# A change to a kernel

A Trainium2 kernel in raw Bass for eight cores. Each change is traced through the code before it is run; then its result is given, and at the end why.

## The inputs

From the reference program:

~~~python
D_MODEL = 1024
BATCH = 4
SEQ = 4096
DEPTH = 1
HEAD_DIM = 64
HEADS_PER_GROUP = D_MODEL // 128
ATT_GROUPS = ((128, 1), (512, 4), (2048, 16))
N_ATT_GROUPS = len(ATT_GROUPS)
N_ATT_HEADS = N_ATT_GROUPS * HEADS_PER_GROUP
ATT_WIDTH = N_ATT_HEADS * HEAD_DIM
ATT_OUT_WIDTH = HEADS_PER_GROUP * HEAD_DIM
ROT_DIM = HEAD_DIM // 4
ROPE_THETA = 500000.0
Q_BLOCK = 128
POOL_WINDOWS = (2, 4, 8, 16)
POOL_GROUPS = len(POOL_WINDOWS)
POOL_GROUP_WIDTH = D_MODEL // 8
POOL_WIDTH = POOL_GROUPS * POOL_GROUP_WIDTH
IN_WIDTH = 3 * ATT_WIDTH + POOL_WIDTH + 2 * D_MODEL
D_FF = -(-8 * D_MODEL // (3 * 256)) * 256
NORM_EPS = 1e-6
kernel_name = "hybrid_dilated_attn_pool_gated_block"
def setup_inputs(seed: int = 0) -> dict:
    key = jax.random.key(seed)
    ks = jax.random.split(key, 16)
    f32 = jnp.float32
    def dense(k, shape, fan_in):
        return jax.random.normal(k, shape, f32) * (fan_in ** -0.5)
    def gain(k, shape):
        return jnp.ones(shape, f32) + 0.02 * jax.random.normal(k, shape, f32)
    return {
        "x": jax.random.normal(ks[0], (BATCH, SEQ, D_MODEL), f32),
        "norm_mix": gain(ks[1], (DEPTH, D_MODEL)),
        "w_in": dense(ks[2], (DEPTH, D_MODEL, IN_WIDTH), D_MODEL),
        "w_pool_group": dense(ks[3], (DEPTH, POOL_GROUPS, POOL_GROUP_WIDTH, POOL_GROUP_WIDTH), POOL_GROUP_WIDTH),
        "pool_scale": gain(ks[4], (DEPTH, POOL_WIDTH)),
        "w_att_branch": dense(ks[5], (DEPTH, ATT_OUT_WIDTH, D_MODEL), ATT_OUT_WIDTH),
        "w_pool_branch": dense(ks[6], (DEPTH, POOL_WIDTH, D_MODEL), POOL_WIDTH),
        "w_out": dense(ks[7], (DEPTH, D_MODEL, D_MODEL), D_MODEL),
        "norm_ffn": gain(ks[8], (DEPTH, D_MODEL)),
        "w_ffn_gate": dense(ks[9], (DEPTH, D_MODEL, D_FF), D_MODEL),
        "w_ffn_up": dense(ks[10], (DEPTH, D_MODEL, D_FF), D_MODEL),
        "w_ffn_down": dense(ks[11], (DEPTH, D_FF, D_MODEL), D_FF),
        "norm_final": gain(ks[12], (D_MODEL,)),
    }
~~~

## The kernel

This version passes the check below. Parts that the changes do not touch are left out, as marked.

~~~python
import numpy as np
import concourse.bass as bass
import concourse.mybir as mybir
from concourse.bass_utils import run_bass_kernel_spmd
from contextlib import ExitStack
from dataclasses import dataclass, field
F32 = mybir.dt.float32
BF16 = mybir.dt.bfloat16
ALU = mybir.AluOpType
AF = mybir.ActivationFunctionType
D = 1024
S = 4096
NT = 2048
DFF = 2816
NJ = 22
EPS = 1e-6
GROUPS = ((128, 1), (512, 4), (2048, 16))
NBLK = (17, 20, 32)
BASE = 16512
UT_H, UT_O, ATT = 0, 8192, 16384
CST, MSK, ONE = 20480, 20608, 21120
A0 = 21248
QK_OFF = (A0, A0 + 3744, A0 + 7968)
V_OFF = (A0 + 2112, A0 + 6048, A0 + 11040)
ACC = A0 + 14112
WP = A0 + 18208
PT = A0 + 21280
RP, RPS, RT1, RT2 = A0 + 22816, A0 + 23584, A0 + 24352, A0 + 24736
TABO = A0 + 25120
NTMP = A0 + 28864
WP2 = A0 + 29888
POOLT = (WP2, A0 + 2048, A0 + 1024, A0)
MERGED, HT4, HT5 = A0 + 3744, A0 + 11936, A0 + 18208
SIG, M12, RING = ACC, ACC + 2048, (TABO, TABO + 2208)
WO = (A0 + 3072, A0 + 24352, A0 + 26656, A0 + 28864, A0 + 29376, A0 + 30912, A0 + 31424, MSK)
ACTT, RS2 = 8192, 19456
FT, SQ2 = ACC, A0
WGU = (TABO, A0 + 3744, A0 + 5792)
WD = (A0 + 7840, A0 + 28192)
SIL = A0 + 10656
OST = (A0 + 27168, A0 + 27680, A0 + 2048, A0 + 2560)
LQK = (4224, 4608, 6144)
TOFF = (0, 2112, 4416)
PIECES = ((2048, 512), (2560, 512), (3072, 512), (3584, 512), (1536, 512), (1024, 512), (512, 512), (0, 512))
LAG, TURN = 15, 5
ADDS = dict(
    one=dict(one=1), vones=dict(vones=1),
    sqa=dict(sq_a=1), sqd=dict(sq_d=1), norm=dict(filled=1, root=2, u=8),
    qk=dict(filled=1, out_a=1), va=dict(filled=1, out_a=1), vd=dict(filled=1, out_d=1),
    gather=dict(rin=32, rps=80), turn=dict(rt=3), back=dict(rout=16, rope=32),
    scores=dict(scored=1, exp=1, masked=1), wsum=dict(summed=1), acc=dict(acc=1), div=dict(den=3, att=2),
    zhalo=dict(filled=1, out_a=4), z=dict(filled=1, out_a=1), zedge=dict(zedge=1), poolmm=dict(filled=1, out_a=1),
    pool=dict(pool=0), gate=dict(filled=1), tanh=dict(out_a=1), yp=dict(filled=1, out_d=1),
    light=dict(branched=1, gm=2), branches=dict(branched=2, gm=3),
    ht=dict(htin=64), zw=dict(zw=16),
    out=dict(outd=1, ht=1), sumsq=dict(sq2a=1), addsq=dict(sq2d=1), mean=dict(stat=1), root2=dict(root2=2),
    ft=dict(ft=1), gu=dict(fg=1, fu=1, sil=1, actt=1), down=dict(downd=1, ht=1), sq7=dict(sq7=1),
    mean2=dict(stat=1), fin=dict(fin=1), hg=dict(hg=1), hgmul=dict(hgm=1))
EMPTIED = dict(norm=("root", 1), qk=("out_a", 0), va=("out_a", 0), vd=("out_d", 0), scores=("exp", 0), acc=("acc", 0),
               zhalo=("out_a", 0), z=("out_a", 0), poolmm=("out_a", 0), tanh=("out_a", 0), yp=("out_d", 0),
               light=("gm", 1), yA=("gm", 2), yP=("gm", 1), out=("ht", 0), root2=("root2", 1), down=("ht", 0),
               sil=("sil", 0), actt=("actt", 0))
# ... lines 63 to 78 left out
class Plan:
    def __init__(self):
        self.order, self.count = [], dict.fromkeys((s for a in ADDS.values() for s in a), 0)
# ... lines 82 to 85 left out
        self.n_item, self.since, self.need, self.even = 0, 0, 1, None
# ... lines 87 to 101 left out
    def put(self, kind, banks=(), **kw):
        it = Item(kind, banks=tuple(banks), **kw)
        it.held = tuple(self.stood[b] for b in it.banks if self.stood[b] is not None)
        for sem, k in ADDS.get(kind, {}).items():
            self.count[sem] += k
        it.at = {**self.count, **self.marks}
        for b in it.banks:
            self.stood[b] = (kind, it)
        self.order.append(it)
        return it
    def emptied_by(self, it, kind, by):
        for b in it.banks:
            if self.stood[b] is not None and self.stood[b][1] is it:
                self.stood[b] = (kind, by)
    def take(self):
        b = 8 - self.nbanks + self.nbank % self.nbanks if self.nbanks > 2 else 4 + self.nbank % 2
        self.nbank += 1
        return (b,)
    def tile(self, u, typ, m, part="own", src=None):
        return lambda: self.put("qk", self.take(), u=u, c=typ, m=m, part=part, src=self.source(src))
    def vtile(self, u, blocks, src=None, on_act=False):
        def emit():
            on_dve = u < 2 and not on_act
            it = self.put("vd" if on_dve else "va", self.take(), u=u, ref=blocks, src=self.source(src))
            self.marks["v_d" if on_dve else "v_a", u] = self.count["out_d" if on_dve else "out_a"]
            return it
        return emit
    def side_by_side(self, items):
        for item in items:
            self.run(item)
        items = self.order[-len(items):]
        for it in items:
            it.side = items
    def source(self, src):
        return self.normed[src] if isinstance(src, int) else src
    def halo(self, u, m=0, src=None):
        return self.tile(u, 1, m, "halo", src)
    def unit_items(self, u):
        items = [self.tile(u, typ, m) for typ in range(2) for m in range(4)]
        items += [self.halo(u, m) for m in range(4 if u % 3 == 2 else 1)]
        blocks = v_blocks(u % 3)
        return items + [self.vtile(u, blocks[b:b + 4]) for b in range(0, len(blocks), 4)], len(items)
    def pair_mode(self, on):
        self.nbanks, self.nbank = 2 if on else 4, 0
    def finish_due(self):
        if self.due and self.norm_q:
            self.put_div()
        self.due = False
    def put_div(self):
        sp, c = self.norm_q.pop(0)
        self.put("div", u=sp, c=c)
    def scores(self, u, s, k=0):
        it = self.put("scores", (0, 1) if k == 0 else (6, 7), u=u, m=s, k=k, c=self.nstep % 3)
        self.nstep += 1
        self.pend.append(it)
    def weighted(self):
        sc = self.pend.pop(0)
        s = sc.m
        self.put("wsum", () if s % 2 else (2, 3), u=sc.u, m=s, ref=sc)
        if s % 2:
            acc = self.put("acc", u=sc.u, m=s // 2)
            self.stood[2] = self.stood[3] = ("acc", acc)
            if sc.u % 3 == 2 and s == 7:
                self.norm_q += [(sc.u // 3, c) for c in range(4)]
    def do_step(self):
        self.finish_due()
        if self.nbanks == 2:
            while self.pend:
                self.weighted()
            for k in range(2):
                self.scores(*self.steps.pop(0), k)
            self.since, self.need = 0, 3
        else:
            if len(self.pend) > 1:
                self.weighted()
            u, s = self.steps.pop(0)
            self.scores(u, s)
            self.since, self.need = 0, 1 + s % 2 if self.even is None else self.even
        self.due = True
    def turn(self):
        _, u, j = self.turns.pop(0)
        self.put("turn", u=u, m=j)
        if j == 3:
            self.put("back", u=u)
    def finish_turns(self):
        while self.turns:
            self.turn()
    def run(self, item, u_done=None):
        it = item()
        self.n_item += 1
        if u_done is not None:
            self.to_gather.append(u_done)
        if self.to_gather and not self.turns:
            v = self.to_gather.pop(0)
            self.put("gather", u=v)
            self.turns += [(self.n_item + TURN + (j if v else 0), v, j) for j in range(4)]
            self.ready[v] = self.n_item + (LAG if v else 14)
        while self.turns and self.turns[0][0] <= self.n_item:
            self.turn()
        self.since += 1
        if self.since == 2:
            self.finish_due()
        if self.since >= self.need and self.steps:
            r = self.ready[self.steps[0][0]]
            if r is not None and r <= self.n_item:
                if self.steps[0] == (0, 0):
                    self.pair_mode(True)
                self.do_step()
        return it
    def retire(self, u):
        while self.steps and self.steps[0][0] <= u:
            self.do_step()
        while self.pend and self.pend[0].u <= u:
            self.weighted()
    def squares(self, i, c0=0, c1=8, half=-1):
        out = []
        for c in range(c0, c1):
            on_dve = c % 2 if half >= 0 else False
            out.append(self.put("sqd" if on_dve else "sqa", m=i, c=c, k=half))
        return out
    def norm(self, i, sq, half=-1):
        self.normed[i] = self.put("norm", self.take(), m=i, k=half, ref=sq, after=self.normed[i - 2] if i > 1 else None)
        if i == 5:
            self.marks["u5"] = self.count["u"]
        return self.normed[i]
    def front(self):
# ... lines 228 to 238 left out
        def half_items(h, src):
            return [self.tile(0, typ, h, "half", src) for typ in range(2)] + [self.vtile(0, b0[2 * h:2 * h + 2], src)]
        def of(u, m):
            return [self.tile(u, 0, m, src=m), self.tile(u, 1, m, src=m),
                    self.vtile(u, b0[4 * m:4 * m + 4] if u == 0 else b1[m:16:4], m, u == 0)]
        def squares(i):
            sq[i] = self.squares(i)
        def norm(i):
            self.norm(i, sq[i])
            if i < 4:
                for k in range(2):
                    self.put("x", m=i + 3, k=k)
# ... lines 251 to 281 left out
        self.put("tab", u=1)
        self.run(a[2])
        self.run(a[5])
        norm(4)
        squares(5)
        self.side_by_side(b[0:2] + b[3:5])
        self.run(self.halo(0, 0, 4), 0)
        for k in range(2):
            self.put("x", m=7, k=k)
        self.run(b[2])
        self.run(b[5])
        norm(5)
        self.run(self.vtile(0, b0[16:17], 4, True))
        squares(6)
        self.run(self.halo(1, 0, 4), 1)
        self.run(self.vtile(1, b1[16:20], 4, True))
        self.pair_mode(False)
        far = [self.tile(2, typ, m) for typ in range(2) for m in range(4)]
        far += [self.halo(2, m, 7 - m) for m in (3, 2)]
        far += [self.vtile(2, b2[k:k + 4]) for k in range(0, 16, 4)]
        far += [self.halo(2, m, 7 - m) for m in (1, 0)]
# ... lines 303 to 322 left out
            if u + 3 < 12:
                self.put("wp", u=u + 3)
            if u == 9:
                for gz in range(3):
                    self.put("zw", c=gz)
            if u == 10:
                self.put("zw", c=3)
                self.put("wpg")
    def pooled(self, z):
        while any(p.m == z.m for p in self.b1_pend):
            self.pool_mm()
        k = z.c + 2 + (2 if z.m == 0 else 0)
        self.count["pool"] += k
        p = self.put("pool", c=z.c, m=z.m, n=k, ref=z, after=self.pre_at.get(z.m))
        self.b1_pend.append(p)
        self.pooled_at[z.c, z.m] = p
    def pool_mm(self):
        p = self.b1_pend.pop(0)
        self.pre_at[p.m] = self.put("poolmm", self.take(), c=p.c, m=p.m, ref=p)
        self.marks["poolt"] = self.count["out_a"]
    def z_item(self, gz, tg):
        def emit():
            if len(self.b1_pend) > 2:
                self.pool_mm()
            it = self.put("z", self.take(), c=gz, m=tg, after=self.edge_at.get(gz))
            if tg < 3:
                self.edge_at[gz] = self.put("zedge", c=gz, m=tg, ref=it)
            self.late.append(it)
            return it
        return emit
    def tanh(self, g):
        self.tanh_at[g.m, g.k] = self.put("tanh", m=g.m, k=g.k, ref=g)
        self.emptied_by(g, "tanh", self.tanh_at[g.m, g.k])
    def gate_item(self, n, held=None):
        def emit():
            g = self.put("gate", self.take(), m=n // 2, k=n % 2)
            if held is None:
                self.tanh(g)
            else:
                held.append(g)
            return g
        return emit
    def yp_item(self, it, bank=None):
        def emit():
            self.yp_at[it] = self.put("yp", (bank,) if bank else self.take(), m=it)
        return emit
    def merge_front(self):
        self.retire(8)
        items, nqk = self.unit_items(11)
        for item in items[8:12] + items[16:20]:
            self.run(item)
        self.finish_turns()
        self.pair_mode(False)
        self.put("zhalo", self.take())
        self.late, self.b1_pend, self.pooled_at, self.pre_at = [], [], {}, {}
        late = self.late
        self.put("gates", c=0)
        self.put("ab", c=0)
        self.put("pb", c=0)
        own, vown = items[0:8], items[12:16]
        for item in own[0:4]:
            self.run(item)
        self.retire(9)
        z = [self.z_item(gz, tg) for gz in (3, 2, 1, 0) for tg in range(4)]
        self.later = []
        g = self.g = [self.gate_item(n, self.later if 8 <= n < 12 else None) for n in range(16)]
        mix = [x_ for k in range(4) for x_ in (own[4 + k], z[k])] + [x_ for k in range(4) for x_ in (vown[k], z[4 + k])]
        mix += [x_ for k in range(4) for x_ in (g[k], z[8 + k])] + [x_ for k in range(3) for x_ in (z[12 + k], g[4 + k])]
        mix += [z[15]]
        self.even = 3
        for k, item in enumerate(mix):
            prev = late.pop(0) if late else None
            done = self.run(item, 11 if item is own[7] else None)
            if item is vown[3]:
                self.wp_last = done
            if prev:
                self.pooled(prev)
            if k == 18:
                self.finish_turns()
                self.put("gates", c=1)
                self.put("ab", c=1)
                self.put("pb", c=1)
            if self.steps and self.steps[0][0] == 11:
                self.even = 0
        left = [g[7]]
        while late:
            self.run(left.pop(0))
            self.pooled(late.pop(0))
        while self.b1_pend or self.steps:
            if self.steps:
                self.do_step()
            if self.b1_pend:
                self.pool_mm()
            if left:
                left.pop(0)()
        self.put("gates", c=2)
        while self.pend:
            self.weighted()
        for it in range(4):
            self.yp_item(it)()
        self.put("pb", c=2)
    def gates(self, it):
        s = it % 2
        gs = [self.put("gate", (4 * s + k,), m=it, k=k) for k in range(2)]
        for g in gs:
            self.tanh(g)
    def branches(self, it):
        s = it % 2
        b = self.branch_at[it] = self.put("branches", (4 * s + 2, 4 * s + 3), m=it)
        self.stood[4 * s + 2], self.stood[4 * s + 3] = ("yA", b), ("yP", b)
# ... lines 433 to 438 left out
        for it in range(32):
# ... lines 440 to 475 left out
    def sumsq(self, c, m, n, k, end=7):
        self.put("sumsq", c=c, m=m, n=n, k=k, ref=self.ht_at[c, m], after=self.sqf_at[c % 2] if c else None)
        if c:
            add = self.sqf_at[c % 2] = self.put("addsq", c=c, m=m, n=n, k=k, part="end" if c == end else "",
                                                after=self.sqo_at[k])
            if c == end:
                self.summed_at = add
# ... lines 483 to 486 left out
        for tg in range(4):
# ... lines 488 to 504 left out
    def mean(self, k, bank):
        self.stat_at = self.sqo_at[k] = self.put("mean", (bank,), k=k, src=self.summed_at)
    def root2(self, k):
        m = self.stat[k] if self.stat else self.stat_at
        self.root_at[k] = self.put("root2", k=k, ref=m, after=self.ft_at[k])
        self.emptied_by(m, "root2", self.root_at[k])
    def put_ft(self, m, c):
        self.ft_at[m % 2] = self.put("ft", m=m, c=c, ref=self.root_at[m % 2])
    stat = None
    def norm_parts(self, tg0):
        self.stat = [None, None]
        def squares(tg, c):
            for x_ in (c, c + 1):
                self.sumsq(x_, tg0 + tg, 512, tg)
        def sums(tg):
            self.mean(tg, 4 + tg)
            self.stat[tg] = self.stat_at
        return [x_ for tg in range(2) for x_ in [lambda tg=tg, c=c: squares(tg, c) for c in range(0, 8, 2)]
                + [lambda tg=tg: sums(tg)]]
# ... lines 524 to 556 left out
        for tg in range(2):
# ... lines 558 to 561 left out
        def fin():
            dc, t0, n, r = fin_q.pop(0)
            self.fin_at[r.k] = self.put("fin", c=dc, m=t0, n=n, ref=r, k=fk[0])
            fk[0] += 1
        def roots(pi, t0, n):
            m = self.sqo_at[0] = self.put("mean2", (pi % 2,), k=pi, n=n, src=self.summed_at)
            r = self.put("root2", k=pi % 2, n=n, ref=m, src=self.fin_at[pi % 2])
            self.emptied_by(m, "root2", r)
            if pi < 3:
                fin_q.extend((dc, t0, n, r) for dc in range(8))
            return r
# ... lines 573 to 594 left out
    def __init__(self, eng):
        self.eng, self.met = eng, {}
    def wait_ge(self, sem, value):
        if value > self.met.get(id(sem), 0):
            self.met[id(sem)] = value
            self.eng.wait_ge(sem, value)
def held_value(held):
    kind, it = held
    sem, early = EMPTIED[kind]
    return sem, it.at[sem] - early
class Memory:
    def __init__(self, nc, es):
        self.nc, self.es, self.nview = nc, es, 0
        def dram(name, shape, dt=F32, kind="ExternalInput"):
            return nc.dram_tensor(name, list(shape), dt, kind=kind).ap()
# ... lines 610 to 615 left out
        ps_s = es.enter_context(nc.psum_tensor("ps_s", [128, 1024], F32))
        ps_o = es.enter_context(nc.psum_tensor("ps_o", [128, 1024], F32))
        ps_p = es.enter_context(nc.psum_tensor("ps_p", [128, 2048], F32))
# ... lines 619 to 632 left out
        self.vs = [bf("v", V_OFF[g], NBLK[g] * 192).rearrange("p (b k) -> p b k", k=192) for g in range(3)]
        self.acc2 = f32("acc", ACC, 4096).rearrange("p (e t) -> p e t", e=2)
        self.pts = [bf("pt", PT + 512 * i, 1024) for i in range(3)]
        self.rp, self.rps, self.rt1, self.rt2 = bf("rp", RP, 1536), bf("rps", RPS, 1536), f32("rt", RT1, 384), f32("rt", RT2, 384)
        self.ntm = [f32("ntm", NTMP + 512 * i, 512) for i in range(2)]
        self.zw = [bf("zw", WP + 512 * gz, 1024).rearrange("p (c n) -> p c n", c=8) for gz in range(4)]
        self.wpgv = bf("wpgs", WP + 2048, 512)
        self.zbuf = [[f32("zbuf", (2 * i + k) * 528, 528) for k in range(2)] for i in range(4)]
        self.tab2 = [f32("ta", 4224 + 528 * i, 528) for i in range(2)]
        self.t16 = f32("t16", 5280, 16)
        self.pre = [bf("pre", 5296 + i * 256, 512) for i in range(4)]
        self.poolt = [bf("poolt", o, 2048) for o in POOLT]
        self.merged = bf("merged", MERGED, 8 * 2048).rearrange("p (c t) -> p c t", c=8)
        self.gate_w = [[bf(("ga", "gp")[k], o + 512 * k, 1024).rearrange("p (c n) -> p c n", c=8) for k in range(2)] for o in RING]
        self.branch_w = [[bf(("ab", "pb")[k], o + 1024 + 256 * k, 512).rearrange("p (c n) -> p c n", c=4) for k in range(2)] for o in RING]
        self.sig = [[f32("sig", SIG + (2 * i + k) * 512, 512) for k in range(2)] for i in range(2)]
        self.m12 = [[f32("m12", M12 + (2 * i + k) * 512, 512) for k in range(2)] for i in range(2)]
        self.sigl = [[f32("sigl", o + 512 * k, 512) for k in range(2)]
                     for o in (6320, 3168, 2112, 1056, 0, 4224, MERGED + 2048, MERGED + 3072)]
# ... lines 652 to 668 left out
    def f32(self, name, off, n):
        return self._at(name, off, n, F32)
    def bf(self, name, off, n):
        return self._at(name, off, n, BF16)
    def _at(self, name, off, n, dt):
        self.nview += 1
        return self.nc.alloc_sbuf_tensor_at(f"{name}_{self.nview}", [128, n], dt, offset=BASE + 4 * off)[:, :]
    def semaphores(self, names):
        for n in names:
            self.sem[n] = self.es.enter_context(self.nc.semaphore(n))
    def u_of(self, i, half=-1):
        t0, n = PIECES[i]
        if half >= 0:
            t0, n = t0 + 256 * half, 256
        return self.uth[:, :, t0:t0 + n] if t0 < 2048 else self.uto[:, :, t0 - 2048:t0 - 2048 + n]
    def x_of(self, i, half=-1):
        return self.piece[i] if half < 0 else self.half[half]
DMA_SEMS = ["cst"] + [f"x{i}" for i in range(8)] + [f"x{i}b" for i in range(8)] + ["msk", "wpg", "rin", "rps", "rout", "rope", "zw", "htin"] + \
# ... lines 687 to 689 left out
def x_landed(i, c=0, half=-1):
    if i == 0:
        return "x0b" if half == 1 else "x0"
    return f"x{i}b" if c >= 4 else f"x{i}"
def tile_of(w, o, c, n):
    return w[:, o:o + c * n].rearrange("p (c n) -> p c n", c=c)
def v_blocks(g):
    d = GROUPS[g][1]
    own = [(b, "own", b // (16 // d) + 128 * d * (b % (16 // d))) for b in range(16)]
    return own + [(16 + r, "halo", 2048 - 128 * d + r) for r in range(d)]
def step_blocks(g, s):
    if g == 1:
        r, q0 = s // 2, 2 * (s % 2)
        return [(4 * r + q, 4 * r + q - 1 if q else 16 + r) for q in (q0, q0 + 1)]
    if g == 0:
        return [(b, b - 1 if b else 16) for b in (2 * s, 2 * s + 1)]
    return [(b, 16 + b) for b in (2 * s, 2 * s + 1)]
def mask_of(mskv, g, s):
    o = 0 if g == 2 else (256 if (s == 0 or (g == 1 and s % 2 == 0)) else 512)
    return mskv[:, o:o + 512].unsqueeze(1).broadcast_to([128, 2, 512])
def own_dst(ap, d, m):
    if d == 1:
        return ap[:, 512 * m:512 * m + 512]
    w = 512 // d
    return ap.rearrange("p (r i) -> p r i", r=d)[:, :, w * m:w * m + w]
def by_residue(ap, d):
    return ap if d == 1 else ap.rearrange("p (i r) -> p r i", r=d)
def chunk_view(ap, g, m):
    if g == 0:
        return ap[:, :, 512 * m:512 * m + 512]
    if g == 1:
        return ap[:, :, m:2048:4]
    return ap.rearrange("p e (i r) -> p e r i", r=16)[:, :, 4 * m:4 * m + 4, :]
def chunk_cont(ap, g):
    return ap.rearrange("p (e r i) -> p e r i", e=2, r=4) if g == 2 else ap.rearrange("p (e t) -> p e t", e=2)
def qk_source(it):
    d = GROUPS[it.u % 3][1]
    if it.part == "half":
        return 128 * it.c, "own", 256 * it.m, 256
    if it.part == "own":
        return 128 * it.c, "own", 512 * it.m, 512
    if d == 16:
        return 128, "halo", 512 * it.m, 512
    return 128, "halo", 2048 - 128 * d, 128 * d
def qk_dest(qk, it):
    d = GROUPS[it.u % 3][1]
    if it.part == "half":
        return qk[:, 2048 * it.c + 256 * it.m:2048 * it.c + 256 * it.m + 256]
    if it.part == "own":
        return own_dst(qk[:, 2048 * it.c:2048 * it.c + 2048], d, it.m)
    if d == 16:
        return own_dst(qk[:, 4096:6144], d, it.m)
    return qk[:, 4096:4096 + 128 * d] if d == 1 else qk[:, 4096:4096 + 128 * d].rearrange("p (r i) -> p r i", r=d)
def turn_cols(it):
    g = it.u % 3
    h = LQK[g] // 16
    return h, slice(it.m * h, it.m * h + h), TOFF[g] + it.m * h, TOFF[g] + LQK[g] // 4 + it.m * h
def tensor_program(pe, plan, M):
    S, need = M.sem, Needs(pe)
    tokens = dict(own=M.uto, halo=M.uth)
    def bank_of(it, k=0):
        return M.bank[it.banks[k]]
    def free(it):
        for held in it.held:
            sem, value = held_value(held)
            need.wait_ge(S[sem], value)
    for it in plan.order:
        kind = it.kind
# ... lines 758 to 768 left out
        elif it.side is not None:
# ... lines 770 to 774 left out
            for c in range(8):
                need.wait_ge(S["u"], it.src.at["u"] - 7 + c)
                for one in it.side:
                    wcol, side, col, n = qk_source(one)
# ... lines 779 to 782 left out
        elif kind == "qk":
# ... lines 784 to 787 left out
            for c in range(8):
                if it.src is not None:
                    need.wait_ge(S["u"], it.src.at["u"] - 7 + c)
                mm = pe.matmul(bank_of(it)[:, 0:n], lhsT=w[:, c, wcol:wcol + 128], rhs=tokens[side][:, c, col:col + n],
                               start=c == 0, stop=c == 7)
            mm.then_inc(S["filled"], 1)
        elif kind in ("va", "vd"):
# ... lines 795 to 797 left out
            for i, (b, side, t0) in enumerate(it.ref):
                for c in range(8):
                    if it.src is not None:
                        need.wait_ge(S["u"], it.src.at["u"] - 7 + c)
                    mm = pe.matmul(bank_of(it)[:, i * 128:(i + 1) * 128], lhsT=tokens[side][:, c, t0:t0 + 127 * d + 1:d],
                                   rhs=w[:, c, 256:384], start=c == 0, stop=c == 7)
# ... lines 804 to 816 left out
        elif kind == "wsum":
            g, sc = it.u % 3, it.ref
            pt, v = M.pts[sc.c], M.vs[g]
            need.wait_ge(S["masked"], sc.at["masked"])
            need.wait_ge(S["out_a"], it.at.get(("v_a", it.u), 0))
            need.wait_ge(S["out_d"], it.at.get(("v_d", it.u), 0))
            need.wait_ge(S["vones"], g + 1)
            free(it)
# ... lines 825 to 842 left out
            free(it)
            for c in range(8):
                mm = pe.matmul(bank_of(it), lhsT=M.zw[it.c][:, c, :], rhs=M.uto[:, c, it.m * 512:it.m * 512 + 512],
                               start=c == 0, stop=c == 7)
            mm.then_inc(S["filled"], 1)
        elif kind == "poolmm":
            need.wait_ge(S["pool"], it.ref.at["pool"])
            need.wait_ge(S["wpg"], 16)
            free(it)
            mm = pe.matmul(bank_of(it), lhsT=M.wpgv[:, it.c * 128:it.c * 128 + 128], rhs=M.pre[it.m], start=True, stop=True)
            mm.then_inc(S["filled"], 1)
        elif kind == "gate":
            dc, tg = divmod(it.m, 4)
            need.wait_ge(S[f"gg{dc % 2}"], 32 * (dc // 2 + 1))
            free(it)
            for c in range(8):
                mm = pe.matmul(bank_of(it), lhsT=M.gate_w[dc % 2][it.k][:, c, :], rhs=M.uto[:, c, tg * 512:tg * 512 + 512],
                               start=c == 0, stop=c == 7)
            mm.then_inc(S["filled"], 1)
        elif kind == "yp":
            dc, tg = divmod(it.m, 4)
            need.wait_ge(S[f"pb{dc % 2}"], 16 * (dc // 2 + 1))
            need.wait_ge(S["out_a"], it.at["poolt"])
            free(it)
            for c in range(4):
# ... lines 868 to 903 left out
        elif kind == "mean":
            need.wait_ge(S["sq2d"], it.src.at["sq2d"])
            free(it)
            pe.matmul(bank_of(it), lhsT=M.onev, rhs=M.sqo[it.k], start=True, stop=True).then_inc(S["stat"], 1)
        elif kind == "gu":
            jb, jj = divmod(it.c, 2)
# ... lines 910 to 947 left out
        elif kind == "mean2":
            n = it.n
            need.wait_ge(S["sq2d"], it.src.at["sq2d"])
            free(it)
            pe.matmul(bank_of(it)[:, 0:n], lhsT=M.onev, rhs=M.sqo[0][:, 0:n], start=True, stop=False)
            need.wait_ge(S["sq7"], it.k + 1)
            pe.matmul(bank_of(it)[:, 0:n], lhsT=M.onev, rhs=M.sqo[1][:, 0:n], start=False, stop=True).then_inc(S["stat"], 1)
def ffn_slot(pp, jb):
    n = jb - 2 if pp == 0 else 9 + jb
    return n % 3, n // 3 + 1
def ffn_passed(pp, jb):
    n = (jb - 2 if pp == 0 else 9 + jb) - 3
    return 4 * (n + 3) if n < 9 else 44 + 4 * (n - 8)
def scalar_program(act, plan, M):
    S, need = M.sem, Needs(act)
    eps = M.cstv[:, 96:97]
    den_of = [(64, 128), (0, 64)]
    for it in plan.order:
        kind = it.kind
# ... lines 967 to 1038 left out
        elif kind == "tanh" and it.m < 8:
            need.wait_ge(S["filled"], it.ref.at["filled"])
            if 1 <= it.m < 5:
                need.wait_ge(S["pool"], plan.pooled_at[4 - it.m, 3].at["pool"])
            elif it.m == 5:
                need.wait_ge(S["pool"], it.at["pool"])
            elif it.m > 5:
                need.wait_ge(S["summed"], 8 * 11)
            act.activation(out=M.sigl[it.m][it.k], in_=M.bank[it.ref.banks[0]], func=AF.Tanh, scale=0.5).then_inc(S["out_a"], 1)
        elif kind == "tanh":
            need.wait_ge(S["filled"], it.ref.at["filled"])
            need.wait_ge(S["att"], 32)
            if it.m >= 10:
                need.wait_ge(S["gm"], plan.branch_at[it.m - 2].at["gm"] - 1)
            act.activation(out=M.sig[it.m % 2][it.k], in_=M.bank[it.ref.banks[0]], func=AF.Tanh, scale=0.5).then_inc(S["out_a"], 1)
        elif kind == "sumsq":
            in_ = M.ht[it.c][:, sumsq_cols(it)]
# ... lines 1056 to 1060 left out
            else:
                if it.after is not None:
                    need.wait_ge(S["sq2d"], it.after.at["sq2d"])
                act.activation(out=M.sqf[it.c % 2][:, 0:it.n], in_=in_, func=AF.Square).then_inc(S["sq2a"], 1)
        elif kind == "root2":
# ... lines 1066 to 1068 left out
            if it.after is not None:
                need.wait_ge(S["ft"], it.after.at["ft"])
            if it.src is not None:
                need.wait_ge(S["fin"], it.src.at["fin"])
            act.activation(out=r, in_=M.bank[it.ref.banks[0]][:, 0:n], func=AF.Ln, scale=1.0, bias=eps).then_inc(S["root2"], 1)
            need.wait_ge(S["root2"], it.at["root2"] - 1)
# ... lines 1075 to 1089 left out
def sumsq_cols(it):
    return slice(it.m, it.m + it.n) if it.m >= 1024 else slice(512 * it.m, 512 * it.m + 512)
def v_views(M, it):
    nb, b0 = len(it.ref), it.ref[0][0]
    by = it.ref[1][0] - b0 if nb > 1 else 1
    out = M.vs[it.u % 3][:, b0:b0 + by * (nb - 1) + 1:by, :].rearrange("p b (h k) -> p b h k", k=64)[:, :, 0:3:2, :]
    return out, M.bank[it.banks[0]][:, 0:nb * 128].rearrange("p (b h k) -> p b h k", b=nb, h=2)
def vector_program(dve, plan, M):
    S, need = M.sem, Needs(dve)
    for it in plan.order:
        kind = it.kind
# ... lines 1101 to 1119 left out
        elif kind == "vd":
            need.wait_ge(S["filled"], it.at["filled"])
            out, in_ = v_views(M, it)
            dve.tensor_copy(out=out, in_=in_).then_inc(S["out_d"], 1)
        elif kind == "turn":
            h, cols, cs, sn = turn_cols(it)
# ... lines 1126 to 1131 left out
            need.wait_ge(S["rt"], rt + 2)
            dve.tensor_tensor(out=M.rp[:, cols], in0=M.rt1[:, 0:h], in1=M.rt2[:, 0:h], op=ALU.add).then_inc(S["rt"], 1)
        elif kind == "scores":
            both = M.pts[it.c].rearrange("p (e k) -> p e k", e=2)
# ... lines 1136 to 1138 left out
        elif kind == "acc":
# ... lines 1140 to 1148 left out
            else:
                need.wait_ge(S["acc"], it.at["acc"] - 1)
                dve.tensor_tensor(out=av, in0=po, in1=av, op=ALU.add).then_inc(S["acc"], 1)
        elif kind == "div":
            cols = slice(512 * it.c, 512 * it.c + 512)
# ... lines 1154 to 1156 left out
                dve.tensor_tensor(out=M.att[pr, it.u, cols], in0=M.acc2[pr, e, cols], in1=M.ntm[it.c % 2][pr, :],
                                  op=ALU.mult).then_inc(S["att"], 1)
        elif kind == "pool":
            gz, tg, z = it.c, it.m, M.zbuf[it.c][it.m % 2]
            cur, lo, sh, done = z, 0, 1, it.at["pool"] - it.n
            need.wait_ge(S["out_a"], it.ref.at["out_a"])
            if tg:
                need.wait_ge(S["zedge"], it.ref.after.at["zedge"])
            need.wait_ge(S["pool"], done)
            for lvl in range(gz + 1):
                nxt, nlo = M.tab2[lvl % 2], lo + sh
                need.wait_ge(S["pool"], done)
                dve.tensor_tensor(out=nxt[:, nlo:528], in0=cur[:, nlo:528], in1=cur[:, nlo - sh:528 - sh],
                                  op=ALU.add).then_inc(S["pool"], 1)
                cur, lo, sh, done = nxt, nlo, 2 * sh, done + 1
            need.wait_ge(S["pool"], done)
            if it.after is not None:
                need.wait_ge(S["filled"], it.after.at["filled"])
            dve.scalar_tensor_tensor(out=M.pre[tg], in0=cur[:, 16:528], scalar=1.0 / 2 ** (gz + 1), in1=z[:, 16:528],
                                     op0=ALU.mult, op1=ALU.subtract).then_inc(S["pool"], 1)
            if tg == 0:
                need.wait_ge(S["pool"], done + 1)
                dve.tensor_tensor(out=M.t16, in0=cur[:, 16:32], in1=M.cstv[:, 28 + gz * 16:44 + gz * 16],
                                  op=ALU.mult).then_inc(S["pool"], 1)
                need.wait_ge(S["pool"], done + 2)
                dve.tensor_tensor(out=M.pre[0][:, 0:16], in0=M.t16, in1=z[:, 16:32], op=ALU.subtract).then_inc(S["pool"], 1)
        elif kind == "yp":
            need.wait_ge(S["filled"], it.at["filled"])
            need.wait_ge(S["out_a"], plan.tanh_at[it.m, 1].at["out_a"])
            dve.scalar_tensor_tensor(out=M.sigl[it.m][1], in0=M.sigl[it.m][1], scalar=1.0, in1=M.bank[it.banks[0]], op0=ALU.add,
                                     op1=ALU.mult).then_inc(S["out_d"], 1)
        elif kind == "light":
            dc, tg = divmod(it.m, 4)
            need.wait_ge(S["branched"], it.at["branched"])
            need.wait_ge(S["out_a"], plan.tanh_at[it.m, 0].at["out_a"])
            dve.scalar_tensor_tensor(out=M.sigl[it.m][0], in0=M.sigl[it.m][0], scalar=1.0, in1=M.bank[it.banks[0]], op0=ALU.add,
                                     op1=ALU.mult).then_inc(S["gm"], 1)
            need.wait_ge(S["gm"], it.at["gm"] - 1)
            need.wait_ge(S["out_d"], plan.yp_at[it.m].at["out_d"])
            dve.tensor_tensor(out=M.merged[:, dc, tg * 512:tg * 512 + 512], in0=M.sigl[it.m][0], in1=M.sigl[it.m][1],
                              op=ALU.add).then_inc(S["gm"], 1)
        elif kind == "branches":
            dc, tg = divmod(it.m, 4)
            s, gm = it.m % 2, it.at["gm"]
            need.wait_ge(S["branched"], it.at["branched"] - 1)
            need.wait_ge(S["out_a"], plan.tanh_at[it.m, 0].at["out_a"])
            if it.m >= 10:
                need.wait_ge(S["gm"], plan.branch_at[it.m - 2].at["gm"])
            dve.scalar_tensor_tensor(out=M.m12[s][0], in0=M.sig[s][0], scalar=1.0, in1=M.bank[it.banks[0]], op0=ALU.add,
                                     op1=ALU.mult).then_inc(S["gm"], 1)
            need.wait_ge(S["branched"], it.at["branched"])
            need.wait_ge(S["out_a"], plan.tanh_at[it.m, 1].at["out_a"])
            dve.scalar_tensor_tensor(out=M.m12[s][1], in0=M.sig[s][1], scalar=1.0, in1=M.bank[it.banks[1]], op0=ALU.add,
                                     op1=ALU.mult).then_inc(S["gm"], 1)
            need.wait_ge(S["gm"], gm - 1)
            dve.tensor_tensor(out=M.merged[:, dc, tg * 512:tg * 512 + 512], in0=M.m12[s][0], in1=M.m12[s][1],
                              op=ALU.add).then_inc(S["gm"], 1)
        elif kind == "out":
            h = M.ht[it.c][:, it.m * 512:it.m * 512 + 512]
            need.wait_ge(S["outd"], it.at["outd"])
            need.wait_ge(S["htin"], 512)
            dve.scalar_tensor_tensor(out=h, in0=M.bank[it.banks[0]], scalar=0.5, in1=h, op0=ALU.mult,
                                     op1=ALU.add).then_inc(S["ht"], 1)
        elif kind == "addsq":
            need.wait_ge(S["sq2a"], it.at["sq2a"])
            if it.c > 1:
                need.wait_ge(S["sq2d"], it.at["sq2d"] - 1)
            if it.part == "end":
                if it.after is not None:
                    need.wait_ge(S["stat"], it.after.at["stat"])
                out = M.sqo[it.k][:, 0:it.n]
            else:
                out = M.sqa[:, 0:it.n]
            dve.tensor_tensor(out=out, in0=M.sqa[:, 0:it.n], in1=M.sqf[it.c % 2][:, 0:it.n], op=ALU.add).then_inc(S["sq2d"], 1)
        elif kind == "ft":
            need.wait_ge(S["root2"], it.ref.at["root2"])
# ... lines 1233 to 1241 left out
        elif kind == "down":
            t0 = it.k if it.part else (2 * it.u + it.m) * 512
            h = M.ht[it.c][:, t0:t0 + it.n]
            need.wait_ge(S["downd"], it.at["downd"])
            dve.tensor_tensor(out=h, in0=M.bank[it.banks[0]][:, 0:it.n], in1=h, op=ALU.add).then_inc(S["ht"], 1)
        elif kind == "fin":
            k = it.k % 10
# ... lines 1249 to 1259 left out
def gpsimd_program(pool, plan, M):
    S, need = M.sem, Needs(pool)
    for it in plan.order:
        kind = it.kind
# ... lines 1264 to 1284 left out
            g = it.u % 3
            n = LQK[g]
            s = M.rout[it.u % 2, 0:32 * n]
            rows = s.rearrange("(q x) -> q x", x=n)
            need.wait_ge(S["rt"], it.at["rt"])
            pool.dma_start(out=s.rearrange("(p x) -> p x", x=n // 4), in_=M.rp[:, 0:n // 4]).then_inc(S["rout"], 16)
            need.wait_ge(S["rout"], 16 * (it.u + 1))
            for e in range(2):
                pool.dma_start(out=M.qk[g][64 * e:64 * e + 16, :], in_=rows[16 * e:16 * e + 16, :]).then_inc(S["rope"], 16)
        elif kind == "zw":
            need.wait_ge(S["filled"], it.at["filled"])
            pool.dma_start(out=M.zw[it.c], in_=tile_of(M.w_in, 36864 + 1024 * it.c, 8, 128)).then_inc(S["zw"], 16)
        elif kind == "wpg":
            pool.dma_start(out=M.wpgv, in_=M.wpg).then_inc(S["wpg"], 16)
        elif kind == "gates":
            dc = it.c
            if dc == 0:
                need.wait_ge(S["rt"], it.at["rt"])
            elif dc == 1:
# ... lines 1304 to 1343 left out
def sync_program(sp, plan, M):
    S, need = M.sem, Needs(sp)
    sp.dma_start(out=M.cstv, in_=M.cst).then_inc(S["cst"], 16)
    for it in plan.order:
        kind = it.kind
# ... lines 1349 to 1357 left out
        elif kind == "gather":
# ... lines 1359 to 1361 left out
            rows, fine = s.rearrange("(q x) -> q x", x=n), s.rearrange("(p x) -> p x", x=n // 4)
            need.wait_ge(S["out_a"], it.at["out_a"])
            for e in range(2):
                sp.dma_start(out=rows[16 * e:16 * e + 16, :], in_=M.qk[g][64 * e:64 * e + 16, :]).then_inc(S["rin"], 16)
# ... lines 1366 to 1396 left out
def build_program():
    nc = bass.Bass("TRN2", target_bir_lowering=False)
    plan = Plan()
    with ExitStack() as es:
        M = Memory(nc, es)
        M.semaphores(dict.fromkeys([*plan.count, *DMA_SEMS]))
        with nc.Block() as block:
            @block.tensor
            def _(pe):
                tensor_program(pe, plan, M)
            @block.scalar
            def _(act):
                scalar_program(act, plan, M)
            @block.vector
            def _(dve):
                vector_program(dve, plan, M)
            @block.gpsimd
            def _(pool):
                gpsimd_program(pool, plan, M)
            @block.sync
            def _(sp):
                sync_program(sp, plan, M)
    return nc
_NC_CACHE = {}
# ... lines 1421 to 1455 left out
    def tiled(w, cols, n):
        k = w.shape[0] // 128
        t = w[:, cols].reshape(k, 128, len(cols) // n, n).transpose(1, 2, 0, 3)
        return np.ascontiguousarray(t.reshape(128, -1))
# ... lines 1460 to 1487 left out
        for gz in range(4):
# ... lines 1489 to 1509 left out
~~~

## The check

Each version is built for the chip and then run in the instruction-level simulator with its race detector on. The run must end, and the outputs must be finite and agree with the reference within bounds. A version can fail by a data race, a semaphore race, a deadlock, NaN or inf, wrong values, a read of memory that it has not written, or a refusal by the build. The simulator fills memory that was never written with NaN and refuses most reads of bytes that still belong to an earlier tile.

## Change 1, to the kernel above

~~~diff
--- before.py
+++ after.py
@@ -50,7 +50,7 @@
     gather=dict(rin=32, rps=80), turn=dict(rt=3), back=dict(rout=16, rope=32),
     scores=dict(scored=1, exp=1, masked=1), wsum=dict(summed=1), acc=dict(acc=1), div=dict(den=3, att=2),
     zhalo=dict(filled=1, out_a=4), z=dict(filled=1, out_a=1), zedge=dict(zedge=1), poolmm=dict(filled=1, out_a=1),
-    pool=dict(pool=0), gate=dict(filled=1), tanh=dict(out_a=1), yp=dict(filled=1, out_d=1),
+    pool=dict(pool=0), sums=dict(sums=0), gate=dict(filled=1), tanh=dict(out_a=1), yp=dict(filled=1, out_d=1),
     light=dict(branched=1, gm=2), branches=dict(branched=2, gm=3),
     ht=dict(htin=64), zw=dict(zw=16),
     out=dict(outd=1, ht=1), sumsq=dict(sq2a=1), addsq=dict(sq2d=1), mean=dict(stat=1), root2=dict(root2=2),
@@ -288,9 +288,9 @@
         self.run(self.halo(0, 0, 4), 0)
         for k in range(2):
             self.put("x", m=7, k=k)
+        norm(5)
         self.run(b[2])
         self.run(b[5])
-        norm(5)
         self.run(self.vtile(0, b0[16:17], 4, True))
         squares(6)
         self.run(self.halo(1, 0, 4), 1)
@@ -331,11 +331,22 @@
     def pooled(self, z):
         while any(p.m == z.m for p in self.b1_pend):
             self.pool_mm()
-        k = z.c + 2 + (2 if z.m == 0 else 0)
+        if z.c == 2 or z.c == 1 and z.m < 3:
+            self.count["sums"] += z.c + 1
+            self.summing.append(self.put("sums", c=z.c, m=z.m, n=z.c + 1, ref=z, src=self.pooled_at.get(self.sums_of)))
+            self.sums_of = z.c, z.m
+        else:
+            self.pool_item(z, z.c + 2 + (2 if z.m == 0 else 0))
+            self.finish_sums()
+    def pool_item(self, z, k, sums=None):
         self.count["pool"] += k
-        p = self.put("pool", c=z.c, m=z.m, n=k, ref=z, after=self.pre_at.get(z.m))
+        p = self.put("pool", c=z.c, m=z.m, n=k, ref=z, src=sums, after=self.pre_at.get(z.m))
         self.b1_pend.append(p)
         self.pooled_at[z.c, z.m] = p
+    def finish_sums(self):
+        while self.summing:
+            it = self.summing.pop(0)
+            self.pool_item(it.ref, 3 if it.m == 0 else 1, it)
     def pool_mm(self):
         p = self.b1_pend.pop(0)
         self.pre_at[p.m] = self.put("poolmm", self.take(), c=p.c, m=p.m, ref=p)
@@ -375,6 +386,7 @@
         self.pair_mode(False)
         self.put("zhalo", self.take())
         self.late, self.b1_pend, self.pooled_at, self.pre_at = [], [], {}, {}
+        self.summing, self.sums_of = [], None
         late = self.late
         self.put("gates", c=0)
         self.put("ab", c=0)
@@ -383,7 +395,7 @@
         for item in own[0:4]:
             self.run(item)
         self.retire(9)
-        z = [self.z_item(gz, tg) for gz in (3, 2, 1, 0) for tg in range(4)]
+        z = [self.z_item(gz - k, tg) for gz in (3, 1) for tg in range(4) for k in range(2)]
         self.later = []
         g = self.g = [self.gate_item(n, self.later if 8 <= n < 12 else None) for n in range(16)]
         mix = [x_ for k in range(4) for x_ in (own[4 + k], z[k])] + [x_ for k in range(4) for x_ in (vown[k], z[4 + k])]
@@ -408,6 +420,7 @@
         while late:
             self.run(left.pop(0))
             self.pooled(late.pop(0))
+        self.finish_sums()
         while self.b1_pend or self.steps:
             if self.steps:
                 self.do_step()
@@ -639,6 +652,7 @@
         self.wpgv = bf("wpgs", WP + 2048, 512)
         self.zbuf = [[f32("zbuf", (2 * i + k) * 528, 528) for k in range(2)] for i in range(4)]
         self.tab2 = [f32("ta", 4224 + 528 * i, 528) for i in range(2)]
+        self.tabg = [f32("tg", o, 528) for o in (7344, WP + 2304)]
         self.t16 = f32("t16", 5280, 16)
         self.pre = [bf("pre", 5296 + i * 256, 512) for i in range(4)]
         self.poolt = [bf("poolt", o, 2048) for o in POOLT]
@@ -1163,7 +1177,10 @@
             if tg:
                 need.wait_ge(S["zedge"], it.ref.after.at["zedge"])
             need.wait_ge(S["pool"], done)
-            for lvl in range(gz + 1):
+            if it.src is not None:
+                need.wait_ge(S["sums"], it.src.at["sums"])
+                cur = M.tabg[gz % 2]
+            for lvl in range(gz + 1 if it.src is None else 0):
                 nxt, nlo = M.tab2[lvl % 2], lo + sh
                 need.wait_ge(S["pool"], done)
                 dve.tensor_tensor(out=nxt[:, nlo:528], in0=cur[:, nlo:528], in1=cur[:, nlo - sh:528 - sh],
@@ -1291,6 +1308,20 @@
             need.wait_ge(S["rout"], 16 * (it.u + 1))
             for e in range(2):
                 pool.dma_start(out=M.qk[g][64 * e:64 * e + 16, :], in_=rows[16 * e:16 * e + 16, :]).then_inc(S["rope"], 16)
+        elif kind == "sums":
+            cur, lo, sh, done = M.zbuf[it.c][it.m % 2], 0, 1, it.at["sums"] - it.n
+            need.wait_ge(S["out_a"], it.ref.at["out_a"])
+            if it.m:
+                need.wait_ge(S["zedge"], it.ref.after.at["zedge"])
+            if it.src is not None:
+                need.wait_ge(S["pool"], it.src.at["pool"])
+            for lvl in range(it.c + 1):
+                nxt, nlo = M.tabg[lvl % 2], lo + sh
+                if done:
+                    need.wait_ge(S["sums"], done)
+                pool.tensor_tensor(out=nxt[:, nlo:528], in0=cur[:, nlo:528], in1=cur[:, nlo - sh:528 - sh],
+                                   op=ALU.add).then_inc(S["sums"], 1)
+                cur, lo, sh, done = nxt, nlo, 2 * sh, done + 1
         elif kind == "zw":
             need.wait_ge(S["filled"], it.at["filled"])
             pool.dma_start(out=M.zw[it.c], in_=tile_of(M.w_in, 36864 + 1024 * it.c, 8, 128)).then_inc(S["zw"], 16)
~~~

### Trace

1. The hunks in order.
 - `ADDS` gains `sums=dict(sums=0)`, a new semaphore that is counted by hand.
 - In `front`, `norm(5)` moves ahead of `self.run(b[2])` and `self.run(b[5])`, which changes bank turns and the order of plan items.
 - `pooled` sends some z tiles to a new GpSimd item "sums"; `pool_item` and `finish_sums` put the DVE item afterwards.
 - `merge_front` initialises `summing, sums_of`.
 - The z order becomes pairs (3,t),(2,t), then (1,t),(0,t).
 - `finish_sums()` is called after the late loop.
 - `tabg` holds two fp32 buffers of 528 words, at 7344 and at WP+2304.
 - The DVE "pool" branch skips its levels when `it.src` is set and reads `M.tabg[gz % 2]`.
 - GpSimd gains the branch "sums".

2. `norm(5)` moved. Could b[2] or b[5] read something that it overwrites? `PIECES[5]` is (1024, 512), so u goes to `uth`. Piece 5's squares are put before both positions, and `squares(6)` stays after both. The v tiles wait on their own `it.src` and on the bank holder through `held`, and both are recomputed by the plan. The lines of `front` that define b are left out. Nothing printed conflicts.

3. The space of `tabg`. The first buffer is 7344..7872. `sigl[0]` ends at 6320+1024 = 7344 and UT_O begins at 8192, so it is a tail of the dead `uth`. `uth` readers are PE projections; `sums` waits `out_a` of its z, whose evacuation follows a later matmul on PE, and matmuls complete in order. The second buffer is WP+2304..WP+2832. `wpgv` takes 512 bf16 = 256 words, WP+2048..WP+2304, and PT is WP+3072. No overlap with either neighbour. The lines for the `wp` slots are left out.

4. Legality and result buffer. GpSimd adds fp32 from SBUF to SBUF, with no PSUM operand. For gz=2 the levels write tabg[0], tabg[1], tabg[0], and the DVE reads `tabg[2 % 2]` = tabg[0]. For gz=1 they write tabg[0], tabg[1], and the DVE reads tabg[1]. Both agree. Each level waits for its predecessor through `need.wait_ge(S["sums"], done)`, so the Q7 cores are held level by level. DVE increments are 3 for m=0 and 1 otherwise, as `3 if it.m == 0 else 1` counts.

5. The order of z by hand: z0=(3,0), z1=(2,0), z2=(3,1), z3=(2,1), z4=(3,2), z5=(2,2), z6=(3,3), z7=(2,3), z8=(1,0), z9=(0,0), z10=(1,1), z11=(0,1), z12=(1,2), z13=(0,2), z14=(1,3), z15=(0,3). In `mix`, z7 has index 15, g[0] 16, z8 17, g[1] 18, z9 19, g[2] 20. A z is pooled after the next item.

6. First trips. z0 gives DVE item p30 with k=7. z1 pops p30 into `poolmm`, then puts sums s20: count 3, `src` = `pooled_at.get(None)` = None, `sums_of`=(2,0). z2 gives p31 and `finish_sums` puts p20, with `after` = the poolmm of p30. z3 gives s21 with `src` = p20, so GpSimd waits for p20's read of tabg[0]. Is reuse of `tabg` ordered here? Yes: `need.wait_ge(S["pool"], it.src.at["pool"])` closes it. z5 likewise finds p21, and z7 finds p22.

7. The turn from gz pair (3,2) to (1,0). z7=(2,3) is pooled at index 16: sums count 12, `sums_of`=(2,3), and s23 is in `summing`. At index 18 z8=(1,0) is pooled. It satisfies `z.c == 1 and z.m < 3`, so it too takes the sums arm, and no `finish_sums` has run since s23. Therefore `pooled_at.get((2, 3))` is None: p23 does not exist yet. s10 is put with `src=None`; p23 is put only at index 20, from z9's `finish_sums`.

8. Does anything else order s10 after p23? s10's waits are `out_a` of z8, no zedge since `it.m` is 0, no pool wait since `it.src` is None, and sums >= 12. z8's evacuation precedes p23 in the plan; part of the scalar code is left out, but a wait there for p23 has no printed support. Does anything order p23 before s10's write? p23 waits `S["sums"]` >= 12, the value s23 leaves, while s10 brings 13 and 14. So s10's first level writes `tabg[0][:, 1:528]` while p23 reads `tabg[0][:, 16:528]`, unordered. In plan order the overwrite is even earlier, as p00 precedes p23 on the DVE and waits for z9. This is a data race, and the value read is probably the wrong one.

9. The buffers `pre`. `pooled` clears items of the same m from `b1_pend` only before its own put. At index 20 z9=(0,0) puts p00, which writes `pre[0]`, and `finish_sums` then puts p23 and p10. p10 also writes `pre[0]`. Its `after` is `pre_at[0]`, the poolmm of p20, popped at z5; the poolmm of p00 is not yet put, since `b1_pend` is [p22, p00, p23, p10]. The matmul for p00 waits for `S["pool"]` at p00's count. p10's write does not wait for that matmul's read of `pre[0]`. In the first half this did not arise, because (2,t) was finished after (3,t+1), with a different m. A second fault, in the reuse of `pre[0]`.

10. Edges. zedge of (1,2) is put with z12 at index 24, before p11, while s11 (index 22) reads columns 0..15 of `zbuf[1][1]`. The scalar code for zedge is not printed, so no finding rests on it.

11. Can a hang come earlier? tanh of m=1 waits p33, put at index 14; tanh of m=2 waits p23, put at index 20, before g[4] at index 25. tanh of g[6] waits p13, put just after it at index 29, as a later DVE item. s10 and p23 come well before that point, and neither fault needs it.

12. Weighing. The missing `src` at the turn from (2,3) to (1,0) leaves `tabg[0]` overwritten by GpSimd with no order against the DVE read, on every schedule; the double use of `pre[0]` follows close behind. The race detector should name one of these before wrong outputs are compared. The forecast is a data race.

Verdict before the run: it fails with a data race (chance of passing: 4 in 100).

### Result

The version failed with a data race.

~~~text
RaceCondition: Single-core race (core 0)
READ(tg_47_89) without proper synchronization with prior op WRITE(tg_47_89) which is Pool instruction #78, but this READ is only synchronized with Pool instructions through #77.
Prior Instruction I-13423 :  PL TensorTensor out=[dt.float32@tg_47_89_set+1:[[528, 128], [1, 527]]] in=[dt.float32@zbuf_39_81_set+1:[[528, 128], [1, 527]], dt.float32@zbuf_39_81_set:[[528, 128], [1, 527]]] op=AluOpType.add  update:S[sums]++1
Current Instruction I-12206 : DVE TensorScalarPtr out=[dt.bfloat16@pre_53_95_set:[[512, 128], [1, 512]]] in=[dt.float32@tg_47_89_set+16:[[528, 128], [1, 512]], 0.125, dt.float32@zbuf_42_84_set+16:[[528, 128], [1, 512]]] op0=AluOpType.mult reverse0=False op1=AluOpType.subtract reverse1=False apply_transpose=False is_tensor_scalar_addr=False is_scalar_tensor_tensor=True is_tensor_tensor_scan=False negate_second_output=False  update:S[pool]++1
~~~

## Trying a fix

Steps 7 and 8 found it: tg_47_89 is `tabg[0]`; I-13423, Pool #78, is s10's first add; I-12206 is p23, ordered only through #77. Put p23 before s10. Step 9's `pre[0]` needs its poolmm first; steps 10 and 11 need p11 before z12 and p13 before g[6].

~~~diff
--- before.py
+++ after.py
@@ -330,7 +330,6 @@
                 self.put("wpg")
     def pooled(self, z):
-        while any(p.m == z.m for p in self.b1_pend):
-            self.pool_mm()
         if z.c == 2 or z.c == 1 and z.m < 3:
+            self.finish_sums()
             self.count["sums"] += z.c + 1
             self.summing.append(self.put("sums", c=z.c, m=z.m, n=z.c + 1, ref=z, src=self.pooled_at.get(self.sums_of)))
@@ -340,4 +339,6 @@
             self.finish_sums()
     def pool_item(self, z, k, sums=None):
+        while any(p.m == z.m for p in self.b1_pend):
+            self.pool_mm()
         self.count["pool"] += k
         p = self.put("pool", c=z.c, m=z.m, n=k, ref=z, src=sums, after=self.pre_at.get(z.m))
@@ -400,6 +401,6 @@
         g = self.g = [self.gate_item(n, self.later if 8 <= n < 12 else None) for n in range(16)]
         mix = [x_ for k in range(4) for x_ in (own[4 + k], z[k])] + [x_ for k in range(4) for x_ in (vown[k], z[4 + k])]
-        mix += [x_ for k in range(4) for x_ in (g[k], z[8 + k])] + [x_ for k in range(3) for x_ in (z[12 + k], g[4 + k])]
-        mix += [z[15]]
+        mix += [x_ for k in range(4) for x_ in (g[k], z[8 + k])]
+        mix += [g[4], z[12], g[5], z[13], z[14], z[15], g[6]]
         self.even = 3
         for k, item in enumerate(mix):
~~~

s10 now finds p23 through `sums_of`, and every write of `pre` follows the matmul before it. With p13 ahead of g[6], ACT's tanh no longer waits for a DVE item behind a mask that likely needs ACT's next exp. Every printed wait in this part then names an earlier plan item. The risk lies in the left-out waits of z, zedge and the pooled evacuation under the new order. A pass is more likely than not. Chance of passing: 77 in 100.

The patched version passed the check.

The pass bears out the cure: s10 now waits for p23's read. The patched version was not run on a chip. No run tested the `pre` hunk or the `mix` hunk alone. "steps 10 and 11 need p11 before z12 and p13 before g[6]" claims too much: the tanh's wait for p13 is printed, but the lines that would make either order a fault, those of zedge and of the mask, are left out.

## Why change 1 failed

The rule comes from the code's semaphores and the Trainium skill's architecture page: engines run in parallel, and unsynchronised access to the same memory is a real hazard. Before the change DVE alone wrote and read the scratch `tab2`, with its `S["pool"]` waits between. A chip would be harmed, because the DVE could read the sums of (1,0) instead.

The trace in hindsight. Steps 7 and 8 decided it, and both hold. Step 8's "a wait there for p23 has no printed support" rested on left-out scalar lines; the message settles that doubt. Steps 2, 3 and 10 also rested partly on left-out lines.

Step 9's overwrite of `pre[0]` holds on recount, but no run showed it. The patched version lacks it, since `pool_item` now puts any pending matmul of the same m before the next write of that `pre` slot is put.

The passing run does not show whether the orders in steps 10 and 11 were faults.

To carry over. When work moves to a second engine through a shared scratch and the reuse wait is looked up in a plan dictionary, check at each lookup, above all where the loop changes phase, that the earlier reader has already been put; a lookup that returns None drops the wait.
